# A change to a kernel

A Trainium2 kernel in raw Bass. Each change is traced through the code before it is run; then its result is given, and at the end why.

## The inputs

From the reference program:

~~~python
D_MODEL = 1024
BATCH = 1
SEQ = 256
DEPTH = 2
DEC_BATCH = 1
DEC_SEQ = 64
PAST_LEN = 512
CHUNK = 64
N_HEADS = 8
HEAD_DIM = 64
D_ATTN = N_HEADS * HEAD_DIM
IDX_HEADS = 8
IDX_DIM = 64
TOPK_MAX = 256
D_CONF = 512
CONF_WIDTH = 31
D_SC = 512
SC_WIDTH = 3
N_BRANCH = 3
D_BRANCH = 512
D_FF = 2816
N_EXPERTS = 8
TOP_K_EXPERTS = 2
D_FF_EXPERT = 1408
N_DENSE = (DEPTH + 1) // 2
N_MOE = DEPTH // 2
EPS = 1e-6
SPLIT_SIZES = (D_ATTN, HEAD_DIM, HEAD_DIM, IDX_HEADS * IDX_DIM, IDX_DIM, IDX_HEADS,
               2 * D_CONF, 3 * D_SC, N_BRANCH * D_MODEL)
D_IN = D_ATTN + 2 * HEAD_DIM + IDX_HEADS * IDX_DIM + IDX_DIM + IDX_HEADS + 2 * D_CONF + 3 * D_SC + N_BRANCH * D_MODEL
kernel_name = "streaming_hybrid_dsa_conformer_shortconv"
~~~

The reference program's inputs, by name, type and shape:

~~~text
x_prompt: float32 [1, 256, 1024]
x_sample: float32 [1, 64, 1024]
cache_k: float32 [2, 1, 512, 64]
cache_v: float32 [2, 1, 512, 64]
cache_idx_k: float32 [2, 1, 512, 64]
state_conv_conformer: float32 [2, 1, 30, 512]
state_conv_short: float32 [2, 1, 2, 512]
c_prompt: float32 [1, 1024]
c_sample: float32 [1, 1024]
w_ada: float32 [2, 1024, 6144]
b_ada: float32 [2, 6144]
g_norm_mix: float32 [2, 1024]
g_norm_ffn: float32 [2, 1024]
w_in: float32 [2, 1024, 6856]
w_dw_conf: float32 [2, 31, 512]
b_dw_conf: float32 [2, 512]
ln_conf_g: float32 [2, 512]
ln_conf_b: float32 [2, 512]
w_dw_short: float32 [2, 3, 512]
w_branch: float32 [2, 3, 512, 1024]
w_out: float32 [2, 1024, 1024]
w_ffn_in: float32 [1, 1024, 5632]
w_ffn_out: float32 [1, 2816, 1024]
w_router: float32 [1, 1024, 8]
b_router: float32 [1, 8]
w_exp_in: float32 [1, 8, 1024, 2816]
w_exp_out: float32 [1, 8, 1408, 1024]
g_final: float32 [1024]
~~~

## The kernel

This version passes the check below. Parts that the changes do not touch are left out, as marked.

~~~python
from contextlib import ExitStack
import numpy as np
import concourse.bass as bass
from concourse import mybir
F32 = mybir.dt.float32
F32R = mybir.dt.float32r
U32 = mybir.dt.uint32
I32 = mybir.dt.int32
ALU = mybir.AluOpType
ACT = mybir.ActivationFunctionType
AX = mybir.AxisListType.X
P = 128
D = 1024
DC = D // P
TP, TS = 256, 64
T = TP + TS
# ... lines 17 to 28 left out
DFF, DFE, NE = 2816, 1408, 8
FC, EC = DFF // P, DFE // P
# ... lines 31 to 50 left out
SLOTS = 4
SLOT = 2 * DC * P
UNIT = SLOT
NP = (2 * T - NE) // P + NE
OUT_AT = (0, 1, 2, 3, 4, 5, 7, 9, EC)
CPP = 12 + len(OUT_AT) - 1
AHEAD = 5
MSLOTS = 10
# ... lines 59 to 61 left out
ADA_FIRST = 4
# ... lines 63 to 68 left out
NOUT = len(OUT_ROWS) - 1
NFFN = FC + 2 * NOUT
# ... lines 71 to 85 left out
def plan():
    ring, pair, tmp, side = {}, {}, {}, {}
# ... lines 88 to 95 left out
        ring[stage, l, j], pair[stage, l, j] = n, q
# ... lines 97 to 104 left out
        for s, (stage, j) in enumerate(SPLIT[:NPROJ]):
# ... lines 106 to 109 left out
        for stage in ("short", "attn", "conf", "out"):
            for j in range(4):
                chunk(stage, l, j)
        for stage in ("glu", "cxs", "short", "attn", "conf", "out"):
# ... lines 114 to 130 left out
def build(nc, x_prompt, x_sample, cache_k, cache_v, cache_idx_k, state_conv_conformer, state_conv_short,
# ... lines 132 to 135 left out
    ring_no, pair_no, tmp_before, side_no = plan()
    with ExitStack() as ctx:
        def sb(name, shape, dt=F32):
            return ctx.enter_context(nc.sbuf_tensor(name, shape, dt))
        def sem(name):
            return ctx.enter_context(nc.semaphore(name))
# ... lines 142 to 144 left out
        ring = loads.enter_context(nc.sbuf_tensor("ring", [P, SLOTS, SLOT], F32))
# ... lines 146 to 151 left out
        tmp = early.enter_context(nc.sbuf_tensor("tmp", [P, 2, 2, T], F32))
# ... lines 153 to 155 left out
        eps = sb("eps", [P, 1])
# ... lines 157 to 165 left out
        ident = sb("ident", [P, P])
# ... lines 167 to 172 left out
        wr = sb("wr", [P, DC, NE])
        br = sb("br", [1, NE])
        iota_i = sb("iota_i", [P, P], I32)
        iota_f = sb("iota_f", [P, P])
# ... lines 177 to 181 left out
        def mb(name, shape, dt=F32):
            return mixer.enter_context(nc.sbuf_tensor(name, shape, dt))
# ... lines 184 to 216 left out
        def eb(name, shape, dt=F32):
            return experts.enter_context(nc.sbuf_tensor(name, shape, dt))
# ... lines 219 to 226 left out
        xrow = eb("xrow", [P, D])
        small = eb("small", [P, 480])
        y_late = eb("y_late", [P, 3, D])
        we_hi_a = eb("we_hi_a", [P, 3, UNIT], F32R)
        loads = ctx.enter_context(ExitStack())
        more = loads.enter_context(nc.sbuf_tensor("more", [P, MSLOTS - SLOTS, UNIT], F32))
# ... lines 233 to 235 left out
        x_tok = tok[:, :].rearrange("p (t d) -> p t d", t=3)
# ... lines 237 to 257 left out
        over, cum, first, later = table(NE), table(NE), table(NE), table(NE)
        is_last, moved, row_at, prod = table(NE), table(3, NE), table(3, NE), table(2, 3, NE)
        pos, pos_ab = table(2, 3), table(2, 3)
        pass_no, ended, pass_e, pass_k = table(NPT), table(NPT, NE), table(NPT), table(NPT)
        gap, w_top, w_ab, swap, row_0 = table(3), table(2, 3), table(2, 3), table(2, 3), table(3, 1)
        row_z, in_z, w_z, row_end = table(3, 1), table(3, 1), table(3, 1), table(1)
        sum_sq, root, r_root = table(3, 1), table(3, 1), table(3, 1)
        assert table_at[0] <= 480
        S0 = y[:, 0:3 * P].rearrange("p (t s) -> p t s", t=3)
# ... lines 267 to 276 stand in the diff
        def we_hi(k):
            u = k % AHEAD
            return we_hi_a[:, u, :] if u < 3 else we_hi_b[:, u - 3, :]
        def we_raw(k):
            u = k % MSLOTS
            return ring[:, u, :] if u < SLOTS else more[:, u - SLOTS, :]
# ... lines 283 to 309 left out
        py = ctx.enter_context(nc.psum_tensor("py", [P, 512], F32))
        consts_ready = sem("consts_ready")
        w_full = [sem(f"w_full{i}") for i in range(SLOTS)]
        side_full = [sem(f"side_full{i}") for i in range(SIDES)]
# ... lines 314 to 320 stand in the diff
        mix_hi_ready = sem("mix_hi_ready")
        mix_lo_ready = sem("mix_lo_ready")
# ... lines 323 to 337 left out
        router_loaded = sem("router_loaded")
# ... lines 339 to 396 left out
        xg_done = sem("xg_done")
# ... lines 398 to 403 left out
        y_saved = sem("y_saved")
# ... lines 405 to 408 left out
        early_scaled = sem("early_scaled")
        x_tr = sem("x_tr")
        x_copied = sem("x_copied")
# ... lines 412 to 418 stand in the diff
        y_gated_ready = sem("y_gated_ready")
        z_done = sem("z_done")
# ... lines 421 to 426 left out
        pool_step = sem("pool_step")
# ... lines 428 to 468 left out
        def mix_rows(buf, l, s, r):
            w = split_width(*SPLIT[s])
            return buf[:, ring_no[(SPLIT[s][0], l, SPLIT[s][1])] % SLOTS, 4 * w * r:4 * w * (r + 1)]
# ... lines 472 to 482 stand in the diff
            def halves(v, src, k):
                return [(v[:, 0:k // 2], src[:, 0:k // 2]), (v[:, k // 2:k], src[:, k // 2:k])]
            def cols(n, src, c0, k=DC, width=2 * P):
                return halves(slot_view(n % SLOTS, k, width), src[:, :, c0:c0 + width], k)
            def two_blocks(n, src, ca, cb, k=DC):
                v = slot_view(n % SLOTS, k, 2 * P)
                return [(v[:, :, 0:P], src[:, :, ca:ca + P]), (v[:, :, P:2 * P], src[:, :, cb:cb + P])]
            def ada_loads(l, m):
                for h in range(2):
                    parts = halves(ada_rows(l, 2 * m + h),
# ... lines 493 to 503 left out
            sp.dma_start(x_tok[:, 0:2, :], x_prompt[0].rearrange("(t p) d -> p t d", p=P)).then_inc(x_loaded, 16)
            sp.dma_start(x_tok[0:TS, 2, :], x_sample[0]).then_inc(x_loaded, 16)
# ... lines 506 to 517 left out
            for l in range(DEPTH):
# ... lines 519 to 575 left out
                else:
                    n0 = ring_no["moe", l, 0]
                    def expert_load(k, win_e, wout_e):
                        if k < 12:
# ... lines 580 to 583 left out
                            parts = halves(v, win_e[:, r:r + 4, c0:c0 + w], 4)
                        else:
                            f, f1 = OUT_AT[k - 12], OUT_AT[k - 11]
                            v = we_raw(k)[:, 0:(f1 - f) * D].rearrange("p (k n) -> p k n", k=f1 - f)
                            src = wout_e[:, f:f1, :]
                            parts = [(v[:, :, h * 512:(h + 1) * 512], src[:, :, h * 512:(h + 1) * 512])
                                     for h in range(2)]
                        for dst, src in parts:
                            sp.dma_start(dst, src).then_inc(e_full[k % MSLOTS], 16)
                    def xrow_load(p):
# ... lines 594 to 600 stand in the diff
                            sp.wait_ge(chunk_done, n0 + k - MSLOTS + 1)
                        expert_load(k, w3["exp_in"][l // 2, 0], w3["exp_out"][l // 2, 0])
                        if k == MSLOTS - 1:
                            for t in range(3):
                                m = P if t < 2 else TS
                                sp.wait_ge(x_copied, 2 * (t + 1))
                                sp.dma_start(x_dram[t * P:t * P + m, :], y_late[0:m, t, :]).then_inc(x_stored, 16)
# ... lines 608 to 611 left out
                    last = sp.value_load(pass_i[0:1, NP:NP + 1], min_val=NE - 1, max_val=NP - 1)
                    def pass_loads(p, is_last):
# ... lines 614 to 616 left out
                        for k in range(CPP):
                            sp.wait_ge(chunk_done, p * CPP + (n0 + k - MSLOTS + 1))
                            expert_load(k, win_e, wout_e)
# ... lines 620 to 641 stand in the diff
                            sp.dma_start(y_prompt[0, t * P:(t + 1) * P, :], x_tok[:, t, :]).then_inc(y_stored, 16)
                        else:
                            sp.dma_start(y_sample[0], x_tok[0:TS, t, :]).then_inc(y_stored, 16)
                    sp.wait_ge(y_stored, 48)
        @block.gpsimd
        def _(pool):
            nc.gpsimd.memset(ident[:], 0.0).then_inc(pool_step, 1)
            nc.gpsimd.memset(ones[:], 1.0).then_inc(consts_ready, 1)
            nc.gpsimd.memset(c32[:], 0.0).then_inc(consts_ready, 1)
            nc.gpsimd.memset(upper[:], 1.0).then_inc(pool_step, 1)
            nc.gpsimd.memset(zeros[:], 0.0).then_inc(consts_ready, 1)
            nc.gpsimd.memset(eps[:], EPS).then_inc(consts_ready, 1)
            nc.gpsimd.iota(iota_i[:], pattern=[[1, P]], base=0, channel_multiplier=0).then_inc(pool_step, 1)
            pool.wait_ge(pool_step, 3)
            nc.gpsimd.affine_select(out=upper[:], in_=upper[:], compare_op=ALU.is_gt, fill=0.0, base=0,
                                    pattern=[[1, P]], channel_multiplier=-1).then_inc(consts_ready, 1)
            nc.gpsimd.tensor_copy(iota_f[:], iota_i[:]).then_inc(consts_ready, 1)
            nc.gpsimd.affine_select(out=ident[:], in_=ident[:], compare_op=ALU.not_equal, fill=1.0, base=0,
                                    pattern=[[-1, P]], channel_multiplier=1).then_inc(consts_ready, 1)
            for l in range(DEPTH):
# ... lines 662 to 669 left out
                for stage, buf, op, os in (("glu", u_conf, UC_P, UC_S), ("cxs", u_short, US_P, US_S)):
                    for j in range(BC):
# ... lines 672 to 677 left out
                        nc.gpsimd.sem_inc(tmp_free, 1)
            rows = (P, P, TS)
# ... lines 680 to 688 left out
            last = pool.value_load(pass_i[0:1, NP:NP + 1], min_val=NE - 1, max_val=NP - 1)
            nc.gpsimd.sem_inc(y_free, 1)
            with pool.Fori(0, last) as p:
                pool.wait_ge(y_saved, p * 16 + 16)
                nc.gpsimd.sem_inc(y_free, 1)
# ... lines 694 to 702 stand in the diff
                for i, (a, b) in enumerate(pairs):
                    ins = nc.tensor.matmul(out, a, b, start=(i == 0), stop=(i == len(pairs) - 1), **kw)
                return ins
            def w_wait(n, it=None):
                if it is None:
                    pe.wait_ge(w_full[n % SLOTS], 32 * (n // SLOTS + 1))
                else:
                    pe.wait_ge(w_full[n % SLOTS], it * 32 + 32 * (n // SLOTS + 1))
# ... lines 711 to 713 left out
            def pair_chunk(stage, l, j, rhs, k=DC, blocks=((0, P), (P, P)), each=None, width=2 * P):
# ... lines 715 to 724 left out
                ins.then_inc(chunk_done, 1)
# ... lines 726 to 751 left out
            def ada_pair(l, m):
                g = ADA_PAIRS * l + m
                if g >= ADA_PAIRS + ADA_AHEAD:
                    pe.wait_ge(mods_added, g)
                elif g >= ADA_LATE:
                    pe.wait_ge(mods_added, g - 1)
                elif g >= ADA_FIRST:
                    pe.wait_ge(mods_added, g)
                elif g >= 3:
                    pe.wait_ge(mods_added, g - 2)
                sums = ada_sums(l, m)
                for h in range(2):
                    beside = (l, 2 * m + h) in side_no
                    if beside:
                        n = side_no[l, 2 * m + h]
                        pe.wait_ge(side_full[n % SIDES], 32 * (n // SIDES + 1))
                    else:
                        w_wait(ring_no["ada", l, 2 * m + h])
                    v = ada_rows(l, 2 * m + h)
                    for i in range(4):
                        for b in range(4):
                            ins = nc.tensor.matmul(sums[32 * b:32 * b + 32, :], c32[:, 4 * h + i, :],
                                                   v[:, i, P * b:P * (b + 1)], start=(h == 0 and i == 0),
                                                   stop=(h == 1 and i == 3))
                    ins.then_inc(ada_done if beside else chunk_done, 1)
            def ada_turn(l, m):
                g = ADA_PAIRS * l + m
                pe.wait_ge(mod_copied, g + 1)
                nc.tensor.transpose(ada_turned(l, m), modrow[:, g % 2, :], ident[:]).then_inc(mod_tr, 1)
# ... lines 781 to 812 left out
            def cache_transposes():
                pe.wait_ge(caches_loaded, 16 * 14)
                pe.wait_ge(rows_loaded[1], 16 * 11)
                for n in range(7):
# ... lines 817 to 827 left out
                    else:
                        for j in range(4):
                            nc.tensor.transpose(b[:, j * 32:j * 32 + CH], hraw[0:CH, l, 0, j * P:(j + 1) * P],
                                                ident[0:CH, 0:CH])
                            ins = nc.tensor.transpose(b[:, j * 32 + CH:j * 32 + 32],
                                                      hraw[0:SH, l, 1, j * P:(j + 1) * P], ident[0:SH, 0:SH])
# ... lines 834 to 844 stand in the diff
                    norm_sums(2 * l)
                pair_chunk("qkv", l, 0, h_rhs, blocks=((0, P),), width=P, each=h_each(2 * l))
                pair_chunk("qkv", l, 1, h_rhs, blocks=((0, P),), width=P)
                ada_pair(l, ADA_AT_QKV[l][1])
# ... lines 849 to 1024 left out
                else:
# ... lines 1026 to 1055 left out
                    rows = (P, P, TS)
# ... lines 1057 to 1062 left out
                    def gather():
                        for c in range(DC):
                            ins = nc.tensor.transpose(lg[:, c * P:(c + 1) * P], xrow[:, c * P:(c + 1) * P], ident[:])
                        ins.then_inc(xg_done, 1)
# ... lines 1067 to 1072 left out
                    base = NFFN
                    pe.wait_ge(ht_copied, 6)
                    pe.wait_ge(s0_ready, 1)
                    pe.wait_ge(x_copied, 6)
                    for c in range(DC):
# ... lines 1078 to 1088 stand in the diff
                        def weights(k, rows_k, w):
                            pe.wait_ge(lo_ready, p * CPP + (base + k + 1))
                            return [x[:, 0:rows_k * w].rearrange("p (k n) -> p k n", k=rows_k)
                                    for x in (we_hi(k), we_lo(k))]
                        def three(bank, x_hi, x_lo, w_hi, w_lo, is_first, is_last):
# ... lines 1094 to 1098 left out
                        for g, w in enumerate(GW):
                            for role in range(2):
# ... lines 1101 to 1106 left out
                                for r in range(0, DC, 4):
# ... lines 1108 to 1111 left out
                                    ins.then_inc(chunk_done, 1)
# ... lines 1113 to 1117 left out
                        for f0, f1 in zip(OUT_AT, OUT_AT[1:]):
                            hi, lo = weights(k, f1 - f0, D)
                            for f in range(f0, f1):
                                if f % 4 == 0:
                                    pe.wait_ge(hidT_split, p * 3 + (f // 4 + 1))
                                for h in range(2):
                                    c = slice(h * 512, (h + 1) * 512)
                                    ins = three(mmp[:, 2 + h, :], hidT_hi[:, f, :], hidT_lo[:, f, :],
                                                hi[:, f - f0, c], lo[:, f - f0, c], f == 0, f == EC - 1)
                            ins.then_inc(chunk_done, 1)
                            k += 1
# ... lines 1129 to 1134 stand in the diff
                    with pe.Fori(0, last) as p:
                        run_pass(p, False)
                    run_pass(last, True)
                    pe.wait_ge(szT_ready, 1)
# ... lines 1139 to 1146 left out
        def _(act):
            copy = nc.scalar.copy
            for row, ap in ((0, c_prompt[0]), (DC, c_sample[0])):
                act.dma_start(crow[row:row + DC, :], ap.rearrange("(c p) -> c p", p=P)).then_inc(c_loaded, 16)
            def row_loads(l):
                v = vrows[:, l, 0, :]
                for row, ap, k in ((R_BADA, b_ada[l], 48), (R_GMIX, g_norm_mix[l], 8), (R_GFFN, g_norm_ffn[l], 8),
                                   (R_BDW, b_dw_conf[l], 4), (R_LNG, ln_conf_g[l], 4), (R_LNB, ln_conf_b[l], 4),
                                   (R_GFIN, g_final, 8)):
                    act.dma_start(v[row:row + k, :], ap.rearrange("(c p) -> c p", p=P)).then_inc(rows_loaded[l], 16)
                for w in range(SW):
                    act.dma_start(v[R_WSH + 4 * w:R_WSH + 4 * w + 4, :],
                                  w_dw_short[l, w].rearrange("(c p) -> c p", p=P)).then_inc(rows_loaded[l], 16)
                act.dma_start(vrows[0:CW * BC, l, 1, :],
                              w_dw_conf[l].rearrange("w (c p) -> (w c) p", p=P)).then_inc(rows_loaded[l], 16)
# ... lines 1162 to 1167 left out
            def ada_evac(l, m):
                g = ADA_PAIRS * l + m
                for h in range(2):
                    if (l, 2 * m + h) in side_no:
                        act.wait_ge(ada_done, side_no[l, 2 * m + h] + 1)
                    else:
                        chunk_wait(ring_no["ada", l, 2 * m + h])
                if g >= 2:
                    act.wait_ge(mod_tr, g - 1)
                copy(modrow[:, g % 2, :], ada_sums(l, m)).then_inc(mod_copied, 1)
# ... lines 1178 to 1188 left out
            def norm_std(k):
                act.wait_ge(sum_ready, k + 1)
                nc.scalar.activation(std[:], py[:, 0:T], ACT.Sqrt, scale=1.0 / D,
                                     bias=eps[:, 0:1]).then_inc(std_ready, 1)
            def norm_scale(k, gain_of, shift_of):
                for c in range(DC):
                    act.wait_ge(xn_ready, DC * k + c + 1)
                    b = shift_of(c)
                    nc.scalar.activation(hT[:, c, 0:TP], hT[:, c, 0:TP], ACT.Identity, scale=gain_of(c),
                                         bias=0.0 if b is None else b).then_inc(h_ready, 1)
            def norm(k, gain_of, shift_of, pairs=range(DC // 2)):
                for j in pairs:
# ... lines 1201 to 1216 stand in the diff
                nc.scalar.activation(tmp[:, t % 2, 1, :], pair(stage, l, j, 1), f1).then_inc(tmp_ready, 1)
                act.wait_ge(tmp_ready, t + 1)
                act.sem_inc(pair_evac, 1)
            for l in range(DEPTH):
# ... lines 1221 to 1223 left out
                    return lambda c: mods[:, l, 24 * which + c, 0:1]
                if l == 0:
# ... lines 1226 to 1236 stand in the diff
                    act.wait_ge(stored, 16 * 10 * l)
                    norm(2 * l, gain_of(0), shift_of(0))
                for c in range(DC):
                    act.wait_ge(h_ready, DC * 2 * l + c + 1)
                    copy(hT_hi[:, c, :], hT[:, c, :]).then_inc(hT_hi_ready, 1)
                for j, (dst, dst_s) in enumerate(((kT, kTs), (ikT, ikTs))):
                    chunk_wait(ring_no["qkv", l, j])
                    copy(dst[:, 0:T], pair("qkv", l, j, 0))
                    copy(dst[:, T:TW], pair("qkv", l, j, 0)[:, TP:T])
                    copy(dst_s[:, l, PAST:NKS], pair("qkv", l, j, 0)[:, TP:T]).then_inc(pair_evac, 1)
                def mix_high(s, r):
                    n = ring_no[(SPLIT[s][0], l, SPLIT[s][1])]
                    act.wait_ge(w_full[n % SLOTS], 32 * (n // SLOTS + 1))
                    if s >= 2 and r == 0:
                        act.wait_ge(half_done, NSPLIT * l + s - 1)
                    if s >= 2 and r == 1:
                        act.wait_ge(chunk_done, ring_no[(SPLIT[s - 2][0], l, SPLIT[s - 2][1])] + 1)
                    copy(mix_hi(l, s, r), mix_rows(ring, l, s, r)).then_inc(mix_hi_ready, 1)
                for r in range(2):
                    mix_high(0, r)
# ... lines 1257 to 1262 stand in the diff
                    for t in range(3):
                        act.wait_ge(kv_tr, 3 * l + t + 1)
                        bank = (lg[:, 0:512], lg[:, 512:1024], px)[t]
                        copy(kvtok[:, t, :], bank[:, 0:328]).then_inc(kv_copied, 1)
                    act.wait_ge(kv_copied, 3 * (l + 1))
                    for dst_p, dst_s, c0 in ((pk, sk, 0), (pik, sik, P), (pv, sv, 2 * P)):
                        act.dma_start(dst_p[l, 0].rearrange("(t p) d -> p t d", p=P),
                                      kvtok[:, 0:2, c0:c0 + HD]).then_inc(stored, 16)
                        act.dma_start(dst_s[l, 0], kvtok[0:TS, 2, c0:c0 + HD]).then_inc(stored, 16)
# ... lines 1272 to 1279 left out
                def evac(stage, j):
# ... lines 1281 to 1284 left out
                    chunk_wait(ring_no[stage, l, j])
# ... lines 1286 to 1390 left out
                def high(k):
# ... lines 1392 to 1394 left out
                    if k >= 2:
                        act.wait_ge(chunk_done, ring_no["ffn", l, k - 2] + 1)
                    copy(wd_hi[:, k % 2, 0:size], ring_flat(n, size)).then_inc(hi_ready, 1)
                def merged_high(j):
                    act.wait_ge(merged_ready, 4 * l + j + 1)
                    c = slice(2 * j, 2 * j + 2)
                    copy(hT_hi[:, c, :], merged[:, c, :]).then_inc(merged_hi_ready, 1)
# ... lines 1402 to 1419 left out
                            merged_high(3)
                if l % 2 == 0:
# ... lines 1422 to 1428 stand in the diff
                            ada_evac(*ADA_AT_FFN[k])
                else:
                    def x_copy(b):
                        t, g = b // 2, b % 2
                        m = P if t < 2 else TS
                        c = slice(g * 512, (g + 1) * 512)
                        act.wait_ge(x_tr, b + 1)
                        copy(y_late[0:m, t, c], x_banks(t)[0:m, c]).then_inc(x_copied, 1)
# ... lines 1437 to 1444 left out
                    for b in range(6):
# ... lines 1446 to 1448 left out
                        copy(x_tok[0:m, t, g * 512:(g + 1) * 512], mmp[0:m, b % 4, :]).then_inc(ht_copied, 1)
                    n0, base = ring_no["moe", l, 0], NFFN
                    def high(k, p=None):
                        kk = k % CPP
                        full = 32 * (k // MSLOTS + 1)
                        if p is None:
                            act.wait_ge(e_full[k % MSLOTS], full)
                        else:
                            act.wait_ge(e_full[k % MSLOTS], p * (32 * CPP // MSLOTS) + full)
                            act.wait_ge(chunk_done, p * CPP + (n0 + k - AHEAD + 1))
                        copy(we_hi(k)[:, 0:sizes[kk]], we_raw(k)[:, 0:sizes[kk]]).then_inc(hi_ready, 1)
                    def gathered():
                        copy(xg_hi[:], lg[:, :].rearrange("p (c s) -> p c s", c=DC)).then_inc(xg_ready, 1)
                    def hid_copy(b):
                        w = min(4, EC - 4 * b)
                        copy(hidT_hi[:, 4 * b:4 * b + w, :],
                             (px, py, px)[b][:, 0:w * P].rearrange("p (f s) -> p f s", f=w)).then_inc(hidT_ready, 1)
                    for k in range(AHEAD):
                        if k == 1:
                            act.wait_ge(gap_ready, 1)
                            nc.scalar.activation(swap[:, 0, :], gap[:], ACT.Exp).then_inc(gap_exp, 1)
# ... lines 1470 to 1477 stand in the diff
                    act.wait_ge(rows_cleared, 16 * NP)
                    act.sem_inc(y_evac, 1)
                    def run_pass(p, is_last):
                        for k in range(CPP):
                            act.wait_ge(chunk_done, p * CPP + (n0 + k + 1))
                            if k in (1, 5, 9):
                                g = k // 4
                                w = GW[g]
                                nc.scalar.activation(hid_tok[:, 512 * g:512 * g + w], mmp[:, 2 * (g % 2), 0:w],
                                                     ACT.Silu).then_inc(silu_ready, 1)
# ... lines 1488 to 1493 left out
                                hid_copy(2)
# ... lines 1495 to 1507 stand in the diff
                                    ins = copy(y[:, h * 512:(h + 1) * 512], mmp[:, 2 + h, :])
                                ins.then_inc(y_evac, 1)
                                act.wait_ge(y_evac, p + 2)
                                act.dma_start(rows_dram[bass.ds(p * P, P), :], y[:]).then_inc(y_saved, 16)
                            if k + AHEAD < CPP or not is_last:
                                high(k + AHEAD, p)
# ... lines 1514 to 1516 left out
                    for t in range(3):
# ... lines 1518 to 1522 left out
                        nc.scalar.activation(root[0:m, t, :], sum_sq[0:m, t, :], ACT.Sqrt, scale=1.0 / D,
                                             bias=eps[0:m, 0:1]).then_inc(root_ready, 1)
            act.wait_ge(stored, 16 * 10 * DEPTH)
        @block.vector
        def _(dve):
            V = nc.vector
            steps = [0]
            def link(ins):
                steps[0] += 1
                ins.then_inc(dve_step, 1)
                dve.wait_ge(dve_step, steps[0])
# ... lines 1534 to 1600 left out
            for l in range(DEPTH):
# ... lines 1602 to 1786 left out
                for j in range(4):
                    merge("conf", j, DC, False)
                    dve.sem_inc(merged_ready, 1)
# ... lines 1790 to 1795 left out
                def add_to_x(j, src, which):
                    for s, ts in enumerate((slice(0, TP), slice(TP, T))):
                        ins = V.scalar_tensor_tensor(xT[:, j, ts], src[:, ts], mods[:, l, 24 * which + 16 + j, s:s + 1],
                                                     xT[:, j, ts], ALU.mult, ALU.add)
                    return ins
                def low(k):
                    n = ring_no["ffn", l, k]
                    size = ffn_size(k)
# ... lines 1804 to 1811 stand in the diff
                    if j < 2:
                        for r in range(2):
                            mix_low(NPROJ + 2 + j, r)
                    if j == 3 and l % 2 == 0:
                        low(0)
                        low(1)
# ... lines 1818 to 1822 left out
                    dve.sem_inc(x_ready, 1)
# ... lines 1824 to 1854 left out
                else:
# ... lines 1856 to 1913 left out
                    dve.sem_inc(passes_ready, 1)
                    link(V.tensor_scalar(row_end, cum[:, NE - 1:NE], NE - 1.0, float(P), ALU.add, ALU.mult))
                    n0, base = ring_no["moe", l, 0], NFFN
                    def low(k, p=None):
                        count = base + k + 1
                        size = sizes[k % CPP]
                        dve.wait_ge(hi_ready, count if p is None else p * CPP + count)
                        V.tensor_tensor(we_lo(k)[:, 0:size], we_raw(k)[:, 0:size], we_hi(k)[:, 0:size].bitcast(F32),
                                        ALU.subtract).then_inc(lo_ready, 1)
                    def low_gathered(count):
                        dve.wait_ge(xg_ready, count)
                        V.tensor_tensor(xg_lo[:], lg[:, :].rearrange("p (c s) -> p c s", c=DC), xg_hi[:].bitcast(F32),
                                        ALU.subtract).then_inc(xg_split, 1)
                    def low_hid(b, count):
                        w = min(4, EC - 4 * b)
                        dve.wait_ge(hidT_ready, count)
                        V.tensor_tensor(hidT_lo[:, 4 * b:4 * b + w, :],
# ... lines 1931 to 1937 stand in the diff
                    link(V.reciprocal(w_top[:, 0, :], gap))
                    link(V.tensor_tensor(w_top[:, 1, :], swap[:, 0, :], w_top[:, 0, :], ALU.mult))
                    link(V.tensor_tensor(swap[:, 0, :], pos[:, 0, :], pos[:, 1, :], ALU.is_lt))
                    link(V.tensor_tensor(swap[:, 1, :], pos[:, 1, :], pos[:, 0, :], ALU.is_lt))
                    for c in range(2):
                        link(V.tensor_tensor(w_ab[:, c, :], swap[:, c, :], w_top[:, 0, :], ALU.mult))
                        link(V.tensor_tensor(gap, swap[:, 1 - c, :], w_top[:, 1, :], ALU.mult))
                        link(V.tensor_tensor(w_ab[:, c, :], w_ab[:, c, :], gap, ALU.add))
# ... lines 1946 to 1959 stand in the diff
                            if k in (3, 7, 11):
                                g = k // 4
                                dve.wait_ge(chunk_done, p * CPP + (n0 + k + 1))
# ... lines 1963 to 1970 left out
                            if k == 16 and not is_last:
# ... lines 1972 to 2005 stand in the diff
                        V.tensor_tensor(y_late[0:m, t, :], z_banks(t)[0:m, :], y_late[0:m, t, :],
                                        ALU.add).then_inc(z_added, 1)
                    def end_row(t):
                        m = P if t < 2 else TS
                        dve.wait_ge(root_ready, t + 1)
                        link(V.reciprocal(r_root[0:m, t, :], root[0:m, t, :]))
# ... lines 2012 to 2042 left out
~~~

## The check

Each version is built for the chip and then run in the instruction-level simulator with its race detector on. The run must end, and the outputs must be finite and agree with the reference within bounds. A version can fail by a data race, a semaphore race, a deadlock, NaN or inf, wrong values, a read of memory that it has not written, or a refusal by the build. The simulator fills memory that was never written with NaN and refuses most reads of bytes that still belong to an earlier tile.

## Change 1, to the kernel above

~~~diff
--- before.py
+++ after.py
@@ -267,10 +267,9 @@
         Sz = y[:, 3 * P:6 * P].rearrange("p (t s) -> p t s", t=3)
         SzT = std
         y_gated = (y, hid_tok[:, 0:D])
-        end_flat = ring[:, :, :].rearrange("p a b -> p (a b)")
-        x_end = end_flat[:, 0:3 * D].rearrange("p (t d) -> p t d", t=3)
-        fin_rows = end_flat[:, 3 * D:4 * D]
-        gate_rows = (xrow, end_flat[:, 4 * D:5 * D])
+        x_end = more[:, MSLOTS - SLOTS - 2:, :].rearrange("p a b -> p (a b)")[:, 0:3 * D].rearrange("p (t d) -> p t d", t=3)
+        fin_rows = ring[:, 1, 0:D]
+        gate_rows = (xrow, ring[:, 0, 0:D])
         rows_dram = nc.dram_tensor("rows_dram", (NP * P, D), F32).ap()
         x_dram = nc.dram_tensor("x_dram", (T, D), F32).ap()
         gate_dram = nc.dram_tensor("gate_dram", (2, D), F32).ap()
@@ -314,7 +313,6 @@
         ada_done = sem("ada_done")
         e_full = [sem(f"e_full{i}") for i in range(MSLOTS)]
         chunk_done = sem("chunk_done")
-        slot_free = [sem(f"slot_free{i}") for i in range(SLOTS)]
         hi_ready = sem("hi_ready")
         lo_ready = sem("lo_ready")
         hl_ready = sem("hl_ready")
@@ -412,7 +410,10 @@
         x_stored = sem("x_stored")
         gate_stored = sem("gate_stored")
         gate_loaded = sem("gate_loaded")
+        x_back = sem("x_back")
         end_loaded = sem("end_loaded")
+        fin_loaded = sem("fin_loaded")
+        early_done = sem("early_done")
         sz_ready = sem("sz_ready")
         sz_tr = sem("sz_tr")
         szT_ready = sem("szT_ready")
@@ -472,11 +473,14 @@
         block = ctx.enter_context(nc.Block())
         @block.sync
         def _(sp):
-            def load(n, parts, it=None, fills=1):
-                if it is not None:
-                    sp.wait_ge(slot_free[n % SLOTS], it * fills + n // SLOTS)
-                elif n >= SLOTS:
-                    sp.wait_ge(slot_free[n % SLOTS], n // SLOTS)
+            split_from = {ring_no["ffn", 0, k]: k for k in range(NFFN)}
+            def slot_wait(n):
+                if n in split_from:
+                    sp.wait_ge(lo_ready, split_from[n] + 1)
+                elif n >= 0:
+                    sp.wait_ge(chunk_done, n + 1)
+            def load(n, parts):
+                slot_wait(n - SLOTS)
                 assert len(parts) == 2
                 for dst, src in parts:
                     sp.dma_start(dst, src).then_inc(w_full[n % SLOTS], 16)
@@ -594,7 +598,7 @@
                         sp.dma_start(xrow[:], rows_dram[bass.ds(p * P, P), :]).then_inc(xrow_full, 16)
                     for k in range(CPP):
                         if k < SLOTS:
-                            sp.wait_ge(slot_free[k], (n0 - 1 - k) // SLOTS + 1)
+                            slot_wait(n0 - SLOTS + (k - n0) % SLOTS)
                         elif k < MSLOTS:
                             sp.wait_ge(x_ready, DC // 2 * (2 * l + 2))
                         else:
@@ -620,22 +624,21 @@
                             if k == MSLOTS + 2 and not is_last:
                                 sp.wait_ge(xg_done, p + 1)
                                 xrow_load(p + 1)
-                            if k == MSLOTS + 2 and is_last:
-                                sp.wait_ge(xg_done, p + 1)
-                                sp.wait_ge(gate_stored, 16 * 2 * DC)
-                                sp.dma_start(gate_rows[0][:], gate_dram[0:1, :].broadcast_to([P, D])
-                                             ).then_inc(gate_loaded, 16)
                     with sp.Fori(1, last) as p:
                         pass_loads(p, False)
                     pass_loads(last, True)
+                    sp.wait_ge(xg_done, last + 1)
+                    sp.wait_ge(gate_stored, 16 * 2 * DC)
+                    sp.dma_start(gate_rows[0][:], gate_dram[0:1, :].broadcast_to([P, D])).then_inc(gate_loaded, 16)
                     sp.wait_ge(x_stored, 16 * 3)
-                    sp.wait_ge(chunk_done, last * CPP + (n0 + 12))
+                    sp.wait_ge(chunk_done, last * CPP + (n0 + MSLOTS))
                     sp.dma_start(x_end[:, 0:2, :], x_dram[0:2 * P, :].rearrange("(t p) d -> p t d", p=P)
-                                 ).then_inc(end_loaded, 16)
+                                 ).then_inc(x_back, 16)
+                    sp.wait_ge(chunk_done, last * CPP + (n0 + MSLOTS + 1))
+                    sp.dma_start(gate_rows[1], gate_dram[1:2, :].broadcast_to([P, D])).then_inc(end_loaded, 16)
                     sp.dma_start(x_end[0:TS, 2, :], x_dram[2 * P:T, :]).then_inc(end_loaded, 16)
-                    sp.dma_start(fin_rows, g_final.unsqueeze(0).broadcast_to([P, D])).then_inc(end_loaded, 16)
-                    sp.wait_ge(chunk_done, last * CPP + (n0 + 13))
-                    sp.dma_start(gate_rows[1], gate_dram[1:2, :].broadcast_to([P, D])).then_inc(end_loaded, 16)
+                    sp.wait_ge(chunk_done, last * CPP + (n0 + MSLOTS + 2))
+                    sp.dma_start(fin_rows, g_final.unsqueeze(0).broadcast_to([P, D])).then_inc(fin_loaded, 16)
                     for t in range(3):
                         sp.wait_ge(out_ready, t + 1)
                         if t < 2:
@@ -694,9 +697,18 @@
             pool.wait_ge(xg_stored, 16 * 6)
             pool.wait_ge(x_stored, 16 * 3)
             for c, (dst, landed) in enumerate(((x_tok, early_rows), (y_late, late_rows))):
+                if c == 1:
+                    pool.wait_ge(chunk_done, last * CPP + (ring_no["moe", 1, 0] + 9))
                 for t in range(3):
                     at = bass.IndirectOffsetOnAxis(ap=pos_i[0:rows[t], c, t:t + 1], axis=0)
                     nc.gpsimd.indirect_dma_start(dst[0:rows[t], t, :], None, rows_dram[:, :], at).then_inc(landed, 16)
+            pool.wait_ge(early_scaled, 3)
+            pool.wait_ge(end_loaded, 16 * 2)
+            nc.gpsimd.tensor_tensor(x_tok[0:TS, 2, :], x_tok[0:TS, 2, :], gate_rows[1][0:TS, :],
+                                    ALU.mult).then_inc(pool_step, 1)
+            pool.wait_ge(pool_step, 4)
+            nc.gpsimd.tensor_tensor(x_tok[0:TS, 2, :], x_tok[0:TS, 2, :], x_end[0:TS, 2, :],
+                                    ALU.add).then_inc(early_done, 1)
         @block.tensor
         def _(pe):
             def group(out, pairs, **kw):
@@ -834,11 +846,12 @@
                     ins.then_inc(cache_tr, 1)
             pe.wait_ge(c_ready, 1)
             ada_pair(0, 0)
+            ada_pair(0, 1)
             norm_sums(0)
-            for m in range(1, ADA_FIRST):
-                ada_pair(0, m)
-                ada_turn(0, m - 1)
-            ada_turn(0, ADA_FIRST - 1)
+            for m in range(ADA_FIRST):
+                ada_turn(0, m)
+                if m + 2 < ADA_FIRST:
+                    ada_pair(0, m + 2)
             for l in range(DEPTH):
                 if l:
                     pe.wait_ge(x_ready, DC // 2 * 2 * l + 3)
@@ -1078,11 +1091,6 @@
                         ins = group(lg[:, c * P:(c + 1) * P], [(x_tok[0:rows[t], t, c * P:(c + 1) * P],
                                                                 S0[0:rows[t], t, :]) for t in range(3)])
                     ins.then_inc(xg_done, 1)
-                    pe.wait_ge(sz_ready, 1)
-                    for t in range(3):
-                        ins = nc.tensor.transpose(py[:, t * P:t * P + rows[t]], Sz[0:rows[t], t, :],
-                                                  ident[0:rows[t], 0:rows[t]])
-                    ins.then_inc(sz_tr, 1)
                     pe.wait_ge(passes_ready, 1)
                     last = pe.value_load(pass_i[0:1, NP:NP + 1], min_val=NE - 1, max_val=NP - 1)
                     def run_pass(p, is_last):
@@ -1129,6 +1137,12 @@
                             if k == 14:
                                 pe.wait_ge(hg_ready, p * 3 + 3)
                                 hid_transposes(2)
+                            if k == 16 and is_last:
+                                pe.wait_ge(sz_ready, 1)
+                                for t in range(3):
+                                    ins = nc.tensor.transpose(py[:, t * P:t * P + rows[t]], Sz[0:rows[t], t, :],
+                                                              ident[0:rows[t], 0:rows[t]])
+                                ins.then_inc(sz_tr, 1)
                             if k == 16 and not is_last:
                                 pe.wait_ge(xrow_full, p * 16 + 16)
                                 gather()
@@ -1201,16 +1215,14 @@
                     square(k, j)
                 norm_std(k)
                 norm_scale(k, gain_of, shift_of)
-            def chunk_wait(n, split=False):
+            def chunk_wait(n):
                 act.wait_ge(chunk_done, n + 1)
-                if not split:
-                    act.sem_inc(slot_free[n % SLOTS], 1)
             def ring_flat(n, size):
                 return ring[:, n % SLOTS, 0:size]
             def pair(stage, l, j, b, m=P):
                 return mmp[0:m, 2 * (pair_no[stage, l, j] % 2) + b, 0:T]
-            def to_tmp(stage, l, j, f0, f1, t, split=False):
-                chunk_wait(ring_no[stage, l, j], split)
+            def to_tmp(stage, l, j, f0, f1, t):
+                chunk_wait(ring_no[stage, l, j])
                 if t >= 2:
                     act.wait_ge(tmp_free, t - 1)
                 nc.scalar.activation(tmp[:, t % 2, 0, :], pair(stage, l, j, 0), f0)
@@ -1226,11 +1238,9 @@
                     for j in range(DC // 2):
                         square(0, j)
                     ada_evac(0, 0)
+                    ada_evac(0, 1)
                     norm_std(0)
-                    row_loads(1)
-                    act.dma_start(wr[:], w_router[0].rearrange("(c p) e -> p c e", p=P)).then_inc(router_loaded, 16)
-                    act.dma_start(br[:], b_router[0:1, :]).then_inc(router_loaded, 16)
-                    for m in range(1, ADA_FIRST):
+                    for m in range(2, ADA_FIRST):
                         ada_evac(0, m)
                     norm_scale(0, gain_of(0), shift_of(0))
                 else:
@@ -1257,6 +1267,10 @@
                 ada_evac(l, ADA_AT_QKV[l][1])
                 for r in range(2):
                     mix_high(1, r)
+                if l == 0:
+                    row_loads(1)
+                    act.dma_start(wr[:], w_router[0].rearrange("(c p) e -> p c e", p=P)).then_inc(router_loaded, 16)
+                    act.dma_start(br[:], b_router[0:1, :]).then_inc(router_loaded, 16)
                 def kv_copies():
                     if l:
                         act.wait_ge(stored, 16 * 10 * l)
@@ -1422,7 +1436,7 @@
                     norm(2 * l + 1, gain_of(1), shift_of(1), pairs=(3,))
                     for k in range(NFFN):
                         if k < FC:
-                            to_tmp("ffn", l, k, ACT.Silu, ACT.Copy, tmp_before["ffn_in", l] + k, split=True)
+                            to_tmp("ffn", l, k, ACT.Silu, ACT.Copy, tmp_before["ffn_in", l] + k)
                         if k + 2 < NFFN:
                             high(k + 2)
                         if k in ADA_AT_FFN:
@@ -1470,8 +1484,6 @@
                         if k == AHEAD - 1:
                             act.wait_ge(xg_done, 1)
                             gathered()
-                            act.wait_ge(sz_tr, 1)
-                            copy(SzT[:], py[:, 0:T]).then_inc(szT_ready, 1)
                         high(k)
                     act.wait_ge(passes_ready, 1)
                     last = act.value_load(pass_i[0:1, NP:NP + 1], min_val=NE - 1, max_val=NP - 1)
@@ -1495,13 +1507,17 @@
                             if k == 16 and not is_last:
                                 act.wait_ge(xg_done, p + 2)
                                 gathered()
-                            if k == 15 and is_last:
+                            if k == 16 and is_last:
+                                act.wait_ge(sz_tr, 1)
+                                copy(SzT[:], py[:, 0:T]).then_inc(szT_ready, 1)
+                            if k == 11 and is_last:
                                 act.wait_ge(ab_ready, 1)
                                 act.wait_ge(early_rows, 16 * 3)
                                 for t in range(3):
                                     m = P if t < 2 else TS
                                     nc.scalar.activation(x_tok[0:m, t, :], x_tok[0:m, t, :], ACT.Copy,
                                                          scale=w_ab[0:m, 0, t:t + 1]).then_inc(early_scaled, 1)
+                                nc.scalar.activation(root[:, 0, :], eps[:, 0:1], ACT.Sqrt)
                             if k == CPP - 1 and not is_last:
                                 act.wait_ge(y_free, p + 1)
                                 for h in range(2):
@@ -1804,8 +1820,6 @@
                     dve.wait_ge(hi_ready, k + 1)
                     V.tensor_tensor(wd_lo[:, k % 2, 0:size], ring[:, n % SLOTS, 0:size],
                                     wd_hi[:, k % 2, 0:size].bitcast(F32), ALU.subtract).then_inc(lo_ready, 1)
-                    dve.wait_ge(lo_ready, k + 1)
-                    dve.sem_inc(slot_free[n % SLOTS], 1)
                 dve.wait_ge(mods_added, (ADA_LATE, DEPTH * ADA_PAIRS)[l])
                 gains(l, 1)
                 for j in range(4):
@@ -1931,7 +1945,9 @@
                                         (px, py, px)[b][:, 0:w * P].rearrange("p (f s) -> p f s", f=w),
                                         hidT_hi[:, 4 * b:4 * b + w, :].bitcast(F32),
                                         ALU.subtract).then_inc(hidT_split, 1)
-                    for k in range(AHEAD - 2):
+                    for k in range(AHEAD):
+                        if k == AHEAD - 2:
+                            low_gathered(1)
                         low(k)
                     dve.wait_ge(gap_exp, 1)
                     link(V.tensor_scalar(gap, swap[:, 0, :], 1.0, None, ALU.add))
@@ -1946,14 +1962,8 @@
                     link(V.tensor_scalar(row_z, pos_ab[:, 1, :].unsqueeze(2), row_end, None, ALU.subtract))
                     link(V.tensor_scalar(in_z, row_z, -0.5, None, ALU.is_gt))
                     link(V.tensor_tensor(w_z, in_z, w_ab[:, 1, :].unsqueeze(2), ALU.mult))
-                    for t in range(3):
-                        ins = V.tensor_scalar(Sz[:, t, :], iota_f[:], row_z[:, t, :], w_z[:, t, :], ALU.is_equal, ALU.mult)
-                    ins.then_inc(sz_ready, 1)
                     link(V.tensor_tensor(w_ab[:, 1, :].unsqueeze(2), w_ab[:, 1, :].unsqueeze(2), w_z, ALU.subtract))
                     dve.sem_inc(ab_ready, 1)
-                    low_gathered(1)
-                    for k in range(AHEAD - 2, AHEAD):
-                        low(k)
                     last = dve.value_load(pass_i[0:1, NP:NP + 1], min_val=NE - 1, max_val=NP - 1)
                     def run_pass(p, is_last):
                         for k in range(CPP):
@@ -1972,34 +1982,43 @@
                                 low_gathered(p + 2)
                             if k + AHEAD < CPP or not is_last:
                                 low(k + AHEAD, p)
+                            if k == 11 and is_last:
+                                dve.wait_ge(y_saved, last * 16)
+                                for t in range(3):
+                                    ins = V.tensor_scalar(Sz[:, t, :], iota_f[:], row_z[:, t, :], w_z[:, t, :],
+                                                          ALU.is_equal, ALU.mult)
+                                ins.then_inc(sz_ready, 1)
+                            if k in (13, 14) and is_last:
+                                t = k - 13
+                                if t == 0:
+                                    dve.wait_ge(gate_loaded, 16)
+                                    dve.wait_ge(x_back, 16)
+                                dve.wait_ge(early_scaled, t + 1)
+                                link(V.tensor_tensor(x_tok[:, t, :], x_tok[:, t, :], gate_rows[0][:], ALU.mult))
+                                link(V.tensor_tensor(x_tok[:, t, :], x_tok[:, t, :], x_end[:, t, :], ALU.add))
                     with dve.Fori(0, last) as p:
                         run_pass(p, False)
                     run_pass(last, True)
                     dve.wait_ge(late_rows, 16 * 3)
-                    for t in range(3):
+                    def add_late(t):
                         m = P if t < 2 else TS
-                        dve.wait_ge(early_scaled, t + 1)
-                        ins = V.scalar_tensor_tensor(y_late[0:m, t, :], y_late[0:m, t, :], w_ab[0:m, 1, t:t + 1],
-                                                     x_tok[0:m, t, :], ALU.mult, ALU.add)
-                    link(ins)
-                    dve.wait_ge(gate_loaded, 16)
-                    dve.wait_ge(end_loaded, 16 * 4)
-                    for t in range(3):
-                        m = P if t < 2 else TS
-                        ins = V.tensor_tensor(y_late[0:m, t, :], y_late[0:m, t, :], gate_rows[t // 2][0:m, :], ALU.mult)
-                    link(ins)
-                    for t in range(3):
-                        m = P if t < 2 else TS
-                        ins = V.tensor_tensor(y_late[0:m, t, :], y_late[0:m, t, :], x_end[0:m, t, :], ALU.add)
-                    link(ins)
-                    dve.wait_ge(y_saved, last * 16)
+                        link(V.scalar_tensor_tensor(y_late[0:m, t, :], y_late[0:m, t, :], w_ab[0:m, 1, t:t + 1],
+                                                    gate_rows[t // 2][0:m, :], ALU.mult, ALU.mult))
+                        link(V.tensor_tensor(y_late[0:m, t, :], y_late[0:m, t, :], x_tok[0:m, t, :], ALU.add))
+                    for t in range(2):
+                        add_late(t)
                     dve.wait_ge(chunk_done, last * CPP + (n0 + CPP))
+                    dve.wait_ge(end_loaded, 16 * 2)
+                    dve.wait_ge(sz_tr, 1)
                     for h in range(2):
                         c = slice(h * 512, (h + 1) * 512)
                         V.tensor_tensor(y_gated[0][:, c], mmp[:, 2 + h, :], gate_rows[0][:, c],
                                         ALU.mult).then_inc(y_gated_ready, 1)
                     V.tensor_tensor(y_gated[1], mmp[:, 2:4, :].rearrange("p a b -> p (a b)"), gate_rows[1],
                                     ALU.mult).then_inc(y_gated_ready, 1)
+                    dve.wait_ge(early_done, 1)
+                    add_late(2)
+                    dve.wait_ge(fin_loaded, 16)
                     def add_z(t):
                         m = P if t < 2 else TS
                         dve.wait_ge(z_done, t + 1)
~~~

### Trace

1. Hunks in order.
- Views: `x_end` moves to the last two slots of `more`, `fin_rows` to ring slot 1, `gate_rows[1]` to ring slot 0.
- Semaphores: `slot_free` is removed; `x_back`, `fin_loaded` and `early_done` are added.
- SP `load`: `slot_wait` uses `chunk_done`, or `lo_ready` for the ffn chunks of layer 0.
- SP first expert pass: `slot_wait(n0 - SLOTS + (k - n0) % SLOTS)` for k < 4.
- SP tail: the gate load moves after the last `pass_loads`, and there are new waits before the end loads.
- Pool: late gathers wait on `chunk_done`; two tensor_tensor are added on `x_tok[0:TS, 2]`.
- PE start: the order of the ada pairs and turns changes.
- PE experts: the Sz transposes into `py` move to k == 16 of the last pass.
- ACT: `chunk_wait` and `to_tmp` lose `split`; ada order changes; `row_loads(1)` and router loads move; the SzT copy moves to k == 16, early scaling to k == 11, and a dummy Sqrt is added.
- DVE: the `slot_free` increment goes; lows are reordered; Sz is built at k == 11; rows 0 and 1 of `x_tok` are gated at k 13 and 14; the tail is rewritten.

2. Constants. `CPP = 12 + len(OUT_AT) - 1`. `OUT_AT` has nine entries, so CPP = 12 + 9 - 1 = 20. MSLOTS = 10, SLOTS = 4, SLOT = 2·8·128 = 2048 floats. `we_raw(k)` takes u = k % 10: u 0 to 3 in `ring`, u 4 to 9 in `more[:, 0..5]`. Every slot is filled twice per pass, by chunks u and u + 10. ACT agrees: `p * (32 * CPP // MSLOTS)` is 64 per pass, two fills of 32.

3. Ring slots with the new waits. `gate_rows[1] = ring[:, 0, 0:D]` lies in u = 0, whose last chunk is k = 10. Chunk k is done at `last * CPP + n0 + k + 1`. The wait `n0 + MSLOTS + 1` is n0 + 11, so chunk 10 is done. `fin_rows` lies in u = 1, last chunk 11, and its wait is n0 + 12. Both closed by those counts: PE finishing a chunk needs its hi and lo parts, which needs the raw reads over.

4. `x_end`. `more[:, MSLOTS - SLOTS - 2:, :]` is `more[:, 4:, :]`, which is u = 8 and u = 9. Flattened it has 4096 floats, and 3072 are taken: rows t = 0 and 1 fill all of u = 8, and t = 2 is the first 1024 floats of u = 9. Which chunks of the last pass use those slots? k = 8 and 18 use u = 8; k = 9 and 19 use u = 9. Chunk 18 is `OUT_AT` 7 to 9, two rows of D, 2048 floats; chunk 19 is 9 to 11, also 2048. So both slots are full of live weights in the second half of the pass.

5. Does SP order the x_end load after those chunks? The last pass's loop is `for k in range(CPP)` with `sp.wait_ge(chunk_done, p * CPP + (n0 + k - MSLOTS + 1))`. Chunk 18 is loaded after n0 + 9, and chunk 19 after n0 + 10. Then come `xg_done`, `gate_stored` and `x_stored`, none of which concerns chunk 18. Then `sp.wait_ge(chunk_done, last * CPP + (n0 + MSLOTS))` asks for n0 + 10, which SP has already waited for to load chunk 19. The x_end DMA into u = 8 therefore starts with nothing but chunk 9 behind it.

6. Could a reader of chunk 18 be finished by then? ACT runs `high(k + AHEAD, p)` at step k after `chunk_done` reaches n0 + k + 1, so `high(18)` comes at k = 13 after n0 + 14. DVE's `low(18)` comes later still. The x_end write needs only n0 + 10. Nor does any line wait on `e_full[8]` before the x_end DMA, so the two weight writes and the x_end write of the same bytes are themselves unordered: the Trainium skill's DMA page says that placing two DMAs on one queue or engine does not order them, and that the completion semaphore does. The same holds for `x_end[0:TS, 2, :]` in u = 9: it waits for n0 + 11, while chunk 19 is read by `high(19)` after n0 + 15. Partitions 0 to 63 overlap.

Does the count hold for every `last`? The minimum is 7, so the last pass always goes through `pass_loads(last, True)` with all 20 chunks. The fault does not depend on data.

7. Remaining places. `slot_wait` for layer-0 ffn: the ring bytes are read by ACT `high` and DVE `low`; `lo_ready >= k + 1` follows `hi_ready >= k + 1`, so both reads are over. Other stages use `chunk_done`; PE consumes the ring directly or the mix halves taken from it. For k < 4 the index is the one of n0 - 4 to n0 - 1 that is congruent to k modulo 4, the right last user.

8. Start of PE: pairs 0 and 1, `norm_sums(0)`, turn 0, pair 2, turn 1, pair 3, turns 2 and 3. ACT does evac 0, 1, `norm_std`, then evac 2, which needs `mod_tr >= 1` from turn 0. Pair 3 needs `mods_added >= 1`, which turn 0 can lead to. Four chunks of pairs 0 and 1 fit the four slots. No cycle in the printed lines; the banks of `ada_sums` and DVE's own order are left out.

9. Pool additions. `pool_step` had three increments at the start in the printed lines, and the first multiply makes 4, which matches `wait_ge(pool_step, 4)`. The operands are SBUF, legal for that engine. `early_scaled >= 3` covers ACT's write of row 2, and `end_loaded` 32 covers gate row 1 and x_end row 2. DVE's `add_late(2)` is after `early_done`.

10. Sz: DVE waits `y_saved` last·16 before writing `y[:, 384:768]`; PE waits `sz_ready`, ACT `sz_tr`, and DVE waits `sz_tr` before overwriting `y` with `y_gated`. DVE at k = 13 issues `low(18)` before blocking on `x_back` and `early_scaled`; ACT scales at k = 11, so no cycle there.

11. Weighing. The x_back DMA writes u = 8 and the second end load writes u = 9 while chunks 18 and 19 of the last pass are still to land or be read. This holds on every schedule as a missing order; wrong weights for the last expert would be its consequence in the values, but the race detector should meet the unordered accesses first. No earlier build refusal or deadlock was found. The forecast is a data race on the `more` slots behind `x_end`.

Verdict before the run: it fails with a data race (chance of passing: 4 in 100).

### Result

The version failed with a data race.

~~~text
RaceCondition: Single-core race (core 0)
WRITE(more) without proper synchronization with prior op WRITE(more) that updates e_full8 to 496, but this WRITE only waited on e_full8 >= 480. Both are SDMA packets (numbered per (queue, engine) ring, over the whole run, in the order their producers registered them): prior is packets on HWDGE queue of SP (qSPDynamicHW) engines 0,1,2,3,4,5,6,7,8,9,10,11,12,13,14,15 (#714 on engine 0); current is packets on HWDGE queue of SP (qSPDynamicHW) engines 0,1,2,3,4,5,6,7,8,9,10,11,12,13,14,15 (#719 on engine 0): same ring (engine 0), but no packet from #714 up to (not including) #719 carries DMB or WB, [cut]
Prior Instruction I-1233 :  SP DMACopy out=[dt.float32@more_set+8192:[[12288, 128], [1024, 2], [1, 512]], R64[SP_bcreg0_lo:SP_bcreg0_hi]] in=[dt.float32@in_w_exp_out_dram_set:R[SP_tmp_1231][[1024, 128], [131072, 2], [1, 512]], R64[SP_bcreg0_lo:SP_bcreg0_hi]] queue=qSPDynamicHW mode=Copy oob_is_err=True cce_op=AluOpType.bypass single_packet=False ant_dge_precooked=True  update:S[e_full8]+=16
Current Instruction I-1259 :  SP DMACopy wait:S[chunk_done]>=R[SP_tmp_1239] out=[dt.float32@more_set+8192:[[12288, 128], [1024, 2], [1, 1024]]] in=[dt.float32@x_dram_set:[[1024, 128], [131072, 2], [1, 1024]]] queue=qSPDynamicHW mode=Copy oob_is_err=True cce_op=AluOpType.bypass single_packet=False ant_dge_precooked=True  update:S[x_back]+=16
~~~

## Trying a fix

Steps 4 to 6 found it. I-1233 is chunk 18's first half, raising `e_full8` from 480 to 496 (7·64 + 32 + 16) at `more` offset 8192, u = 8; I-1259 is the `x_back` load. The repair needs bytes dead by n0 + 10, and by n0 + 11 for `x_end[0:TS, 2, :]`.

~~~diff
--- before.py
+++ after.py
@@ -268,5 +268,5 @@
         SzT = std
         y_gated = (y, hid_tok[:, 0:D])
-        x_end = more[:, MSLOTS - SLOTS - 2:, :].rearrange("p a b -> p (a b)")[:, 0:3 * D].rearrange("p (t d) -> p t d", t=3)
+        x_end = more[:, 0:3, D:2 * D]
         fin_rows = ring[:, 1, 0:D]
         gate_rows = (xrow, ring[:, 0, 0:D])
~~~

The view takes the upper halves of u = 4, 5 and 6. Their last full chunks are 4 to 6, done by n0 + 7; chunks 14 to 16 hold one row each and load only `0:D`. The waits for n0 + 10 and n0 + 11 thus suffice, the early gating stays, and no space is added. The left-out `sizes` likely match. The main risk is a hidden fault later in the pass, such as reuse of `py` by the moved Sz transposes. Chance of passing: 77 in 100.

The patched version passed the check.

The check's pass bears out the cause, in the simulator alone, since the patched version was not run on a chip. The patch cures the fault: the end rows now lie in halves that chunks 14 to 16 leave free. It adds no wait and gives up no overlap or part of the change. The forecast's "likely match" for `sizes` was a guess at left-out lines. The pass found no fault at `py`. No other printed place needs mending.

## Why change 1 failed

The rule comes from the message and from the Trainium skill's DMA page: one ring does not order two writes; the completion semaphore does. Before the change `x_end` lay in ring slots 0 and 1, whose last fills are chunks 10 and 11, and SP waited for n0 + 12, which covers both.

A chip has the same hazard. `high(18)` reads the slot only after n0 + 14, so `x_end` may replace weights before use, or late weights may replace `x_end` (not run).

The trace in hindsight. The forecast before the first run was right, and steps 4 to 6 decided it. Recounted, these hold: 64 per pass, 20 chunks, and the loads of chunks 18 and 19 after n0 + 9 and n0 + 10.

The words of step 6, "Nor does any line wait on `e_full[8]`", are too wide: ACT's `high(8)` waits for chunk 8's fill, and through `chunk_done` that gives SP the 480 of the message. The wait missing for the message's pair of writes is one that covers chunk 18's fill.

Step 8 left open the `ada_sums` banks and DVE's order, which stand in left-out lines. The patched version keeps that start order and passed, outputs compared. The second overlap, `x_end[0:TS, 2, :]` over chunk 19 in u = 9, is not reported by the message; it follows from the code, and the patched version lacks it, as that row moved to the upper half of u = 6.

To carry over. When a buffer is moved into slots of a rotating weight store, list every fill of those slots in the last pass and their sizes; a wait that covers the earlier fill says nothing about a refill already issued, even on the same DMA queue.
